# A change to a kernel

A Trainium2 kernel in raw Bass. Each change is traced through the code before it is run; then its result is given, and at the end why.

## The inputs

From the reference program:

~~~python
D_MODEL = 2048
BATCH = 1
SEQ = 256
DEPTH = 2
N_A_LAYERS = DEPTH // 2
N_B_LAYERS = DEPTH - N_A_LAYERS
HEAD_DIM = 128
ROT_DIM = HEAD_DIM // 4
ROPE_THETA = 500000.0
NORM_EPS = 1e-6
NEG_INF = -1e30
A_PATTERNS = ((128, 1), (512, 4), (2048, 16))
N_A_GROUPS = len(A_PATTERNS)
A_HEADS = 8
A_GROUP_WIDTH = A_HEADS * HEAD_DIM
A_QKV_WIDTH = N_A_GROUPS * 3 * A_GROUP_WIDTH
BAND_BLOCK = 128
B_HEADS = 8
B_QK_WIDTH = B_HEADS * 2 * HEAD_DIM
B_V_DIM = 2 * HEAD_DIM
B_V_WIDTH = B_HEADS * B_V_DIM
Q_BLOCK = 128
D_FF = 4 * D_MODEL
N_MOD = 6
kernel_name = "yoco_dilated_diffattn_adaln_trunk"
~~~

The reference program's inputs, by name, type and shape:

~~~text
x: float32 [1, 256, 2048]
c: float32 [1, 2048]
positions: int32 [1, 256]
ada_w: float32 [2, 2048, 12288]
ada_b: float32 [2, 12288]
norm_g: float32 [2, 2, 2048]
a_w_qkv: float32 [1, 2048, 9216]
a_q_gain: float32 [1, 3, 128]
a_k_gain: float32 [1, 3, 128]
a_w_o: float32 [1, 1024, 2048]
kv_ada_w: float32 [2048, 4096]
kv_ada_b: float32 [4096]
kv_norm_g: float32 [2048]
kv_w_k: float32 [2048, 2048]
kv_w_v: float32 [2048, 2048]
kv_k_gain: float32 [2, 128]
b_w_q: float32 [1, 2048, 2048]
b_q_gain: float32 [1, 2, 128]
b_lambda: float32 [1, 4, 128]
b_subln_g: float32 [1, 256]
b_w_o: float32 [1, 2048, 2048]
mlp_w1: float32 [2, 2048, 8192]
mlp_w2: float32 [2, 8192, 2048]
~~~

## The kernel

This version passes the check below. Parts that the changes do not touch are left out, as marked.

~~~python
import math
from contextlib import ExitStack
import numpy as np
import concourse.bass as bass
from concourse import mybir
P = 128
SEQ = 256
T = SEQ // P
D = 2048
KT = D // P
NC = 512
PK = 2
# ... lines 13 to 17 left out
GROUPS = 3
# ... lines 19 to 26 left out
MAPS = 4
# ... lines 28 to 72 left out
def trunk(nc, gate_rows, x_in, vecs_in, pos_in, gain_rot_in, gain_cols_in, subg_in, lamb_in, ada_in, bias_cols_in, w_in, out):
    ctx = ExitStack()
    with ctx:
# ... lines 76 to 210 left out
        def _(sp):
# ... lines 212 to 260 left out
            for g in range(GROUPS):
                for c in range(0 if g else 2, 6 if g < GROUPS - 1 else 5):
# ... lines 263 to 295 left out
        def _(pe):
# ... lines 297 to 300 left out
            def claim_main(par):
                n[f"ro{par}"].up()
                pe.wait_ge(read_out[par], n[f"ro{par}"].n)
            def gemm(par, pairs, hi, lo, side=None, ready=None):
                claim_main(par)
                for j in range(pairs):
                    n["w"].up()
                    s = (n["w"].n - 1) % SLOTS
                    if ready:
                        ready(j)
                    pe.wait_ge(lo_done, n["w"].n)
                    for k in range(PK):
                        kt = PK * j + k
                        wc = slice(k * NC, (k + 1) * NC)
                        for t in range(T):
                            acc_ps, tc = main[par][t], slice(t * P, (t + 1) * P)
                            pe.matmul(acc_ps[:, :], hi[:, kt, tc], w_hi[:, s, wc], start=(kt == 0), stop=False)
                            pe.matmul(acc_ps[:, :], hi[:, kt, tc], w_lo[:, s, wc], start=False, stop=False)
                            last = pe.matmul(acc_ps[:, :], lo[:, kt, tc], w_hi[:, s, wc], start=False,
                                             stop=(kt == PK * pairs - 1))
                    last.then_inc(mm_done, 1)
                    for step in (side or {}).get(j, ()):
                        step()
            def piece(par, pairs, hi, lo, j, s, tiles):
                for k in range(PK):
                    kt, wc = PK * j + k, cols(k, NC)
                    for t in tiles:
                        acc_ps, tc = main[par][t], cols(t, P)
# ... lines 329 to 345 left out
            def gemm_leave(par, pairs, hi, lo, side=None, units=True):
                claim_main(par)
                for j in range(pairs - HOLD):
                    piece(par, pairs, hi, lo, j, next_piece(), range(T)).then_inc(mm_done, 1)
# ... lines 350 to 352 left out
                for j in range(pairs - HOLD, pairs):
                    held.append((j, next_piece()))
                    last = piece(par, pairs, hi, lo, *held[-1], (0,))
                last.then_inc(tile_done, 1)
                for j, s in held:
                    piece(par, pairs, hi, lo, j, s, (1,)).then_inc(mm_done, 1)
# ... lines 359 to 362 left out
            def gemm_arrive(par):
                claim_main(par)
# ... lines 365 to 367 left out
                for j in range(HOLD):
                    held.append((j, next_piece()))
                    pe.wait_ge(hT_split, made + j + 1)
                    piece(par, PIECES, hT_hi, hT_lo, *held[-1], (0,))
# ... lines 372 to 374 left out
                for j, s in held:
                    pe.wait_ge(hT_split, made + HOLD + j + 1)
                    piece(par, PIECES, hT_hi, hT_lo, j, s, (1,)).then_inc(mm_done, 1)
# ... lines 378 to 381 left out
                for j in range(HOLD, PIECES):
                    s = next_piece()
                    pe.wait_ge(hT_split, made + HOLD + j + 1)
                    piece(par, PIECES, hT_hi, hT_lo, j, s, range(T)).then_inc(mm_done, 1)
            def pair_transposes(b, source):
                for k in range(PK):
                    for t in range(T):
                        at = k * T * P + t * P
                        last = pe.transpose(tr[b][:, at:at + P], source(k, t), ident[:, :])
                return last
            def build(pairs=PIECES, source=None, modulate=True, ahead=4, between=0):
                first, made, made_split = [n["tr0"].n, n["tr1"].n], [0], n["split"].n
                n["split"].up(pairs if modulate else 0)
                def transposes():
                    j = made[0]
                    made[0] += 1
                    claim_tr(j % 2)
                    if source is None:
                        n["staged"].up()
                        pe.wait_ge(staged, n["staged"].n)
                        last = pair_transposes(j % 2, lambda k, t: stx[:, j % 2, (t * PK + k) * P:(t * PK + k + 1) * P])
                    else:
                        last = pair_transposes(j % 2, lambda k, t: source(PK * j + k, t))
                    last.then_inc(hT_full, 1)
                def ready(j):
                    if modulate:
                        pe.wait_ge(hT_split, made_split + j + 1)
                    else:
                        late = between if j >= pairs - 2 else 0
                        pe.wait_ge(tr_free[j % 2], first[j % 2] + j // 2 + 2 + late)
                for _ in range(ahead):
                    transposes()
                return {j: [transposes] for j in range(pairs - ahead)}, ready
            def qk_transposes():
                pe.wait_ge(roped, n["roped"].up())
                for t in range(T):
                    claim_tr(t)
                    for m in range(MAPS):
                        last = pe.transpose(tr[t][:, m * P:(m + 1) * P], sta[:, t, m * P:(m + 1) * P], ident[:, :])
                    last.then_inc(qk_full, 1)
            def scores(m, q0=0):
                def step():
                    if m == 0:
                        for b in range(2):
                            pe.wait_ge(tr_free[b], n[f"tr{b}"].n + 1)
                    pe.wait_ge(sc_free, n["sc"].up())
                    q, k = qT[:, q0 + m, :], kT[:, m, :]
                    pe.matmul(sc[:, 0:P], q[:, 0:P], k[:, 0:P], start=True, stop=True)
                    pe.matmul(sc[:, P:3 * P], q[:, P:2 * P], k[:, :], start=True, stop=True).then_inc(sc_full, 1)
                return step
            def p_transposes(i, m, ready, name):
                def step():
                    pe.wait_ge(ready, n[name].up())
                    claim_tr(i)
                    for c in range(3):
                        last = pe.transpose(tr[i][:, c * P:(c + 1) * P], sm[:, m, c * P:(c + 1) * P], ident[:, :])
                    last.then_inc(pt_full, 1)
                return step
            def pv(i, width, at, v0):
                a, b = ov[:, at:at + width], ov[:, at + width:at + 2 * width]
                pe.matmul(a, pT[:, i, 0:P], vv[:, 0, v0:v0 + width], start=True, stop=True)
                pe.matmul(b, pT[:, i, P:2 * P], vv[:, 0, v0:v0 + width], start=True, stop=False)
                return pe.matmul(b, pT[:, i, 2 * P:3 * P], vv[:, 1, v0:v0 + width], start=False, stop=True)
            def wait_pt(i, later=0):
                pe.wait_ge(tr_free[i], n[f"tr{i}"].n + 1 - later)
            def values_ready(par, back):
                pe.wait_ge(read_out[par], n[f"ro{par}"].n + 1 - back)
            def pv_pair(pair, par, back, later=(0, 0)):
                def step():
                    pe.wait_ge(ov_free, n["ov"].up())
                    values_ready(par, back)
                    for i in range(2):
                        wait_pt(i, later[i])
                        last = pv(i, HD, 2 * HD * i, (2 * pair + i) * HD)
                    last.then_inc(ov_full, 1)
                return step
            def pv_head(h, back, later=0):
                def step():
                    pe.wait_ge(ov_free, n["ov"].up())
                    values_ready(1, back)
                    wait_pt(h, later)
                    pv(h, 2 * HD, 0, h * 2 * HD).then_inc(ov_full, 1)
                return step
            def attn_a(par, back):
# ... lines 466 to 471 stand in the diff
                        {1: pt, 2: [pv_head(0, back)], 4: [pv_head(1, back, back)]})
            def also(side, *others):
                side = {j: list(steps) for j, steps in side.items()}
                for other in others:
                    for j, steps in other.items():
                        side[j] = side.get(j, []) + list(steps)
                return side
            def all_of(*sides):
                for side in sides:
                    for j in sorted(side):
                        for step in side[j]:
                            step()
            head_claim = {}
            def head_transposes(j, source=None):
                def step():
                    claim_tr(j % 2)
                    head_claim[j] = n[f"tr{j % 2}"].n
                    if source is None:
                        pe.wait_ge(staged, n["staged"].up())
                        last = pair_transposes(j % 2, lambda k, t: stx[:, j % 2, (t * PK + k) * P:(t * PK + k + 1) * P])
                    else:
                        last = pair_transposes(j % 2, lambda k, t: source(PK * j + k, t))
                    last.then_inc(hT_full, 1)
                return step
            def first_two(pairs, early, side):
                order = [(c, j) for js in (range(early), range(early, pairs)) for c in range(2) for j in js]
                for i, (c, j) in enumerate(order):
                    if j == 0:
                        claim_main(c)
                    s = next_piece()
                    if c == 0:
                        pe.wait_ge(tr_free[j % 2], head_claim[j] + 1)
                    piece(c, pairs, hT_hi, hT_lo, j, s, range(T)).then_inc(mm_done, 1)
                    for step in side.get(i, ()):
                        step()
            qk = {3: [qk_transposes]}
            pe.sem_inc(mm_done, SLOTS)
            pe.wait_ge(consts, 2)
            pe.wait_ge(vec_in, 16)
            claim_tr(0)
            pe.transpose(tr[0][:, 0:96], cols_in[0:96, :], ident[0:96, 0:96]).then_inc(vec_full, 1)
            def spread_c():
                for q in range(4):
                    for k in range(4):
                        last = pe.matmul(c_banks[q][:, cols(k, P)], c_act[:, 4 * q + k:4 * q + k + 1].to_broadcast([P, P]),
                                         ident[:, :], start=True, stop=True)
                    last.then_inc(c_wide, 1)
            def first_transposes(j):
                claim_tr(j % 2)
                pe.wait_ge(staged, n["staged"].up())
                pair_transposes(j % 2, lambda k, t: stx[:, j % 2, (t * PK + k) * P:(t * PK + k + 1) * P]
                                ).then_inc(hT_full, 1)
            def first_piece(j, part):
                if j == 0 and part < 2:
                    claim_main(1 - part)
                if j == 0 and part == 2:
                    pe.wait_ge(x_sq, 4)
                if part == 0:
                    pe.wait_ge(modulated, j + 1)
                fills, s = divmod(n["w"].n, SLOTS)
                n["w"].up()
                pe.wait_ge(raw_in[s], 16 * (fills + 1))
                banks = (main[1], main[0], (sc, ov))[part]
                for k in range(PK):
                    for t in range(T):
                        last = pe.matmul(banks[t][:, :], stb[:, j % 2, cols(k * T + t, P)], w_raw[:, s, cols(k, NC)],
                                         start=(j == 0 and k == 0), stop=(j == PIECES - 1 and k == PK - 1))
                last.then_inc(mm_done, 1)
            pe.wait_ge(c_ready, 1)
            spread_c()
            for j in range(2):
                first_transposes(j)
            for j in range(PIECES):
                for part in range(3):
                    first_piece(j, part)
                if j + 2 < PIECES:
                    first_transposes(j + 2)
            n["split"].up(PIECES)
# ... lines 550 to 556 stand in the diff
                    gemm(1, *h, side={1: [qk_transposes], 5: [qk_transposes]})
                scores_, values_ = attn_a(0, 1)
                gemm(0, *h, side=also(scores_, qk))
                early = {}
                if last:
                    ahead = attn_a(1, 0)[0]
# ... lines 563 to 569 stand in the diff
                group(g, g == GROUPS - 1)
            scores_, values_ = attn_a(1, 1)
            scores_[3][0]()
            first_two(PIECES // 2, 2, {1: values_[0], 2: values_[1] + values_[2],
                                       3: [head_transposes(2), pv_pair(1, 1, 1, (1, 0))],
                                       4: [head_transposes(3)]})
            gemm(0, PIECES // 2, hT_hi, hT_lo)
            gemm_leave(1, PIECES // 2, hT_hi, hT_lo)
            def mlp(final):
                gemm_arrive(0)
                def block(last=False):
                    first = [n["tr0"].n, n["tr1"].n]
                    def hidden(par):
                        def step():
                            pe.wait_ge(read_out[par], n[f"ro{par}"].n + 1)
                            for kp in range(2):
                                claim_tr(kp)
                                pair_transposes(
                                    kp, lambda k, t: sta[:, t, (PK * kp + k) * P:(PK * kp + k + 1) * P]
                                ).then_inc(mid_full, 1)
                        return step
                    def mid_ready(j):
                        pe.wait_ge(tr_free[j % 2], first[j % 2] + j // 2 + 2)
                    sides = [{2: [hidden(1 - c % 2)]} for c in range(1, 5)]
                    for c in range(1, 4):
                        gemm(c % 2, *h, side=sides[c - 1])
                    gemm(0, PIECES, mid_hi, mid_lo, side=sides[3], ready=mid_ready)
                    for c in range(1, 3):
                        gemm(c % 2, PIECES, mid_hi, mid_lo)
                    if last:
                        gemm_leave(1, PIECES, mid_hi, mid_lo, units=not final)
                    else:
                        gemm(1, PIECES, mid_hi, mid_lo)
                        gemm(0, *h)
                for _ in range(3):
                    block()
                block(True)
            mlp(False)
            gemm_arrive(0)
            for ch in range(1, 4):
                gemm(ch % 2, *h, side=qk)
            kept_split = n["split"].n
            n["split"].up(PIECES)
            gemm(0, *h, side=qk, ready=lambda j: pe.wait_ge(hT_split, kept_split + j + 1))
            gemm(1, *h, side=qk)
            def heads(kt, t):
                return head_out[:, kt // 2, t, (kt % 2) * P:(kt % 2 + 1) * P]
            for u in range(1, 4):
                scores_, values_ = attn_b((u - 1) * MAPS, 1)
                gemm(0, *h, side=scores_)
                last_unit = attn_b(3 * MAPS, 0)
                early = {5: last_unit[0][0], 6: [*last_unit[0][1], head_transposes(0, heads), head_transposes(1, heads)],
                         7: last_unit[0][2]} if u == 3 else {}
                gemm(1, *h, side=also(values_, qk, early))
            def head_done(j):
                def step():
                    pe.wait_ge(ov_free, n["ov"].n + j - 6)
                    head_transposes(j, heads)()
                return step
            scores_, values_ = last_unit
            scores_[3][0]()
            pe.wait_ge(ov_free, n["ov"].n + 1)
            first_two(PIECES, 6, {0: [head_transposes(2, heads), head_transposes(3, heads)],
                                  1: [head_transposes(4, heads), head_transposes(5, heads)],
                                  4: values_[1], 5: [pv_head(0, 0)], 6: [pv_head(1, 1)],
                                  8: [head_done(6)], 9: [head_done(7)]})
            gemm(0, *h)
            gemm_leave(1, *h)
            mlp(True)
        @block.scalar
        def _(act):
            n = Counts()
            def split():
                n["w"].up()
                fills, s = divmod(n["w"].n - 1, SLOTS)
                act.wait_ge(raw_in[s], 16 * (fills + 1))
                act.activation(w_hi[:, s, :], w_raw[:, s, :], ACT.Copy).then_inc(hi_done, 1)
            def chunk(pieces, side=None):
                for j in range(pieces + 1):
                    for step in (side or {}).get(j, ()):
# ... lines 650 to 657 left out
            def qk_stats(par, back=4, places=None):
                def step():
                    ended(back)
                    for t in range(T):
                        for m in range(MAPS):
                            i = t * MAPS + m
                            square = places[t][:, m * P:(m + 1) * P] if places else st_b[:, i * P:(i + 1) * P]
                            last = act.activation(square, main[par][t][:, m * P:(m + 1) * P],
# ... lines 666 to 669 left out
            def qk_scale(par):
                def step():
                    act.wait_ge(rstd_done, n["rstd"].up())
                    act.wait_ge(qk_full, n["qk"].n)
                    for t in range(T):
                        for m in range(MAPS):
                            i = t * MAPS + m
                            last = act.activation(sta[:, t, m * P:(m + 1) * P], main[par][t][:, m * P:(m + 1) * P],
# ... lines 678 to 680 left out
                    act.sem_inc(read_out[par], 1)
                return step
            def move_tile0(dst, first, kinds=1):
                def step():
                    n["qk"].up(2)
                    act.wait_ge(qk_full, n["qk"].n - 1)
# ... lines 687 to 692 left out
            def values(par, back=4):
                def step():
                    ended(back)
                    act.activation(vv[:, 0, :], main[par][0][:, :], ACT.Copy)
                    act.activation(vv[:, 1, :], main[par][1][:, :], ACT.Copy).then_inc(read_out[par], 1)
# ... lines 698 to 717 left out
            def move_pt():
                n["pt"].up(2)
                act.wait_ge(pt_full, n["pt"].n - 1)
# ... lines 721 to 874 left out
            def group(g, last):
                if g:
                    chunk(PIECES, {4: [qk_stats(0), move_pt], 5: [qk_scale(0)], 6: [move_pt], 8: [move_tile0(q4, g)]})
                    chunk(PIECES, {4: [qk_stats(1)], 5: [qk_scale(1)], 8: [move_tile0(k4, GROUPS + g)]})
                    chunk(PIECES, {4: [values(0)]})
                else:
                    chunk(PIECES, {3: [qk_stats(1, 5, unread), qk_scale(1)], 5: [move_tile0(q4, g), qk_stats(0, 6, unread)],
                                   6: [qk_scale(0)], 7: [first_values], 8: [move_tile0(k4, GROUPS + g)]})
                chunk(PIECES, {4: [qk_stats(1)], 5: [qk_scale(1)], 8: [move_tile0(q4, g), exps()]})
                chunk(PIECES, {4: [qk_stats(0), move_pt], 5: [qk_scale(0)], 6: [move_pt],
                               8: [move_tile0(k4, GROUPS + g)]})
                if not last:
                    chunk(PIECES, {4: [values(1)], 8: [exps()]})
            for g in range(GROUPS):
                group(g, g == GROUPS - 1)
            heads = [high(j, None, back=SLOTS) for j in range(PIECES)]
            chunk(PIECES // 2, {3: heads[0:2], 4: [values(1), exps(), move_pt]})
            chunk(PIECES // 2, {2: [move_pt, stage_heads(2)], 3: [heads[2], stage_heads(3)], 4: [heads[3]]})
            for c in range(2):
                chunk(PIECES // 2, {4: [squares_of(c)]})
            def mlp(final, sections):
                chunk(PIECES, arrive([squares_of(2)], sections))
                def block(last=False):
                    def relu(par):
                        def step():
                            ended(4)
                            for t in range(T):
                                last = act.activation(sta[:, t, :], main[par][t][:, :], ACT.Relu)
# ... lines 903 to 906 left out
                            last.then_inc(read_out[par], 1)
# ... lines 908 to 939 left out
            n["ov"].up(4 * GROUPS)
            chunk(PIECES, {4: [qk_stats(0)], 5: [qk_scale(0)], 8: [move_tile0(k4, 6, 2)]})
            for u in range(1, 4):
                chunk(PIECES, {4: [values(1)], 7: [exps_of(0)], 8: [exps_of(1)]})
                chunk(PIECES, {4: [qk_stats(0), move_pt], 5: [qk_scale(0)], 6: [sub_stats],
                               8: [move_tile0(k4, 6, 2), sub_stats]})
            chunk(PIECES, {3: heads[0:2], 4: [values(1), exps_of(0), exps_of(1)], 5: heads[2:4], 6: heads[4:6], 8: [move_pt]})
# ... lines 947 to 951 left out
        def _(dve):
# ... lines 953 to 992 left out
            def invert_rms():
                dve.wait_ge(rms_done, n["rms"].up())
                dve.reciprocal(rstd[:, :], rms[:, :]).then_inc(rstd_done, 1)
            def rope(first, kinds=1):
                def step():
                    dve.wait_ge(scaled, n["scaled"].up())
                    rotary = st_a[:, :].rearrange("p (m e) -> p m e", e=HD)[:, :, 0:ROT]
                    swapped = rotary.rearrange("p m (h e) -> p m h e", h=2)[:, :, ::-1, :]
                    by_kind = rotary.rearrange("p (m c) e -> p m c e", c=kinds)
                    gain = gain_rot[:, first:first + kinds, :].unsqueeze(1)
                    chained(dve.tensor_tensor(by_kind, by_kind,
                                              gain.to_broadcast([P, T * MAPS // kinds, kinds, ROT]), ALU.mult))
                    dve.tensor_tensor(rot[:, 0], rotary, cos8[:, :, :], ALU.mult)
                    chained(dve.tensor_tensor(rot[:, 1].rearrange("p m (h e) -> p m h e", h=2), swapped,
                                              sin8[:, :, :, :], ALU.mult))
                    dve.tensor_tensor(rotary, rot[:, 0], rot[:, 1], ALU.add).then_inc(roped, 1)
                return step
            def move_tile1(dst, first, kinds=1):
                def step():
                    dve.wait_ge(qk_full, n["qk"].up(2))
# ... lines 1013 to 1041 left out
            def move_pt():
                dve.wait_ge(pt_full, n["pt"].up(2))
# ... lines 1044 to 1051 left out
            def merge(quad, pair, den_too=True):
                def step():
                    dve.wait_ge(ov_full, n["ov"].up())
                    if pair == 1 and den_too:
                        chained(dve.tensor_tensor(den[:, quad, :], den[:, quad, :], corr8[:, :], ALU.mult))
                        dve.tensor_tensor(den[:, quad, :], den[:, quad, :], d8[:, :], ALU.add)
                    for i in range(2):
                        for t in range(T):
                            m = 2 * pair + i
                            o = group_out[:, quad * MAPS + m, t, :]
                            last = dve.scalar_tensor_tensor(
                                out=o, in0=o, scalar=corr8[:, 2 * m + t:2 * m + t + 1],
                                in1=ov[:, (i * T + t) * HD:(i * T + t + 1) * HD], op0=ALU.mult, op1=ALU.add)
                    last.then_inc(ov_free, 1)
                return step
# ... lines 1067 to 1097 left out
            def pair(j, keep=False):
# ... lines 1099 to 1171 left out
            def arrive(keep=False, soon=False):
# ... lines 1173 to 1176 left out
                early = [sum_part, leave(0), tile_recip(0), stage_unit(0)]
                if soon:
                    early = [leave(0), sum_part, tile_recip(0), stage_unit(0)]
                side = {0: early if soon else [],
                        2: [*([] if soon else early), units[0], leave(1, 2), *kept[0]],
                        3: [units[1], tile_recip(1), stage_unit(2), *kept[1], counted],
                        4: [units[2], *kept[2], units[3], *kept[3]]}
                for j in range(HOLD, PIECES):
                    side[j + 1] = [pair(j, keep=keep)]
# ... lines 1186 to 1212 left out
            dve.memset(gate_cols[:, :, :], 0.0)
            freq = np.float32(500000.0) ** (-np.arange(0, ROT, 2, dtype=np.float32) / np.float32(ROT))
            for i in range(HALF):
                last = dve.memset(inv_freq[:, i:i + 1], float(freq[i]))
            chained(last)
            dve.wait_ge(vec_full, 1)
            dve.tensor_copy(vec[:, :, :].rearrange("p a b -> p (a b)"), tr[0][:, 0:96]).then_inc(tr_free[0], 1)
            dve.wait_ge(tr_free[0], 2)
            dve.sem_inc(vec_done, 1)
            dve.wait_ge(c_exp, 1)
            chained(dve.tensor_scalar(c_act[:, :], c_act[:, :], 1.0, None, ALU.add))
            chained(dve.reciprocal(c_act[:, :], c_act[:, :]))
            dve.tensor_tensor(c_act[:, :], c_act[:, :], vec[:, V_C, :], ALU.mult).then_inc(c_ready, 1)
            dve.wait_ge(dist_done, 1)
            for g, low_bits in enumerate((3, 15)):
                last = dve.tensor_scalar(residue_i[:, g * P:(g + 1) * P], dist[:, :], low_bits, None, ALU.bitwise_and)
            chained(last)
            dve.tensor_scalar(residue[:, :], residue_i[:, :], 0.0, NEG, ALU.is_gt, ALU.mult).then_inc(residue_done, 1)
            dve.wait_ge(bias_in, 16)
            for section, g in GAIN_OF.items():
                last = dve.scalar_tensor_tensor(out=biasc[:, section, :], in0=biasc[:, section, :], scalar=1.0,
                                                in1=vec[:, V_G + g, :], op0=ALU.add, op1=ALU.mult)
            chained(last)
            for q in range(2, 4):
                dve.wait_ge(c_wide, q + 1)
                dve.tensor_copy(c_row[:, cols(q, NC)], c_banks[q][:, :]).then_inc(c_spread, 1)
            dve.wait_ge(c_spread, 4)
            for free in read_out:
                dve.sem_inc(free, 1)
            def angles():
                dve.wait_ge(small_in, 16 * 2)
                lm = st_a[:, 0:NC].rearrange("p (a b) -> p a b", a=4)
                dve.tensor_tensor_reduce(gate_flat[:, 0:P], lm[:, 0, :], lm[:, 1, :], 1.0, 0.0, ALU.mult, ALU.add, lam[:, 0:1])
                dve.tensor_tensor_reduce(gate_flat[:, P:2 * P], lm[:, 2, :], lm[:, 3, :], 1.0, 0.0, ALU.mult, ALU.add,
                                         lam[:, 1:2]).then_inc(lam_dot, 1)
                chained(dve.tensor_copy(pos_f[:, :], pos_i[:, :]))
                ang, mag = small[:, 0:T * HALF], small[:, T * HALF:2 * T * HALF]
                for t in range(T):
                    last = dve.tensor_scalar(ang[:, t * HALF:(t + 1) * HALF], inv_freq[:, :], pos_f[:, t:t + 1], None, ALU.mult)
                chained(last)
                magic = 1.5 * 2.0 ** 23
                chained(dve.tensor_scalar(turns[:, :], ang, 1.0 / (2 * math.pi), magic, ALU.mult, ALU.add))
                chained(dve.tensor_scalar(turns[:, :], turns[:, :], -magic, None, ALU.add))
                c1 = 6.28125
                c2 = round((2 * math.pi - c1) * 2 ** 20) / 2 ** 20
                for part in (c1, c2, 2 * math.pi - c1 - c2):
                    chained(dve.scalar_tensor_tensor(out=ang, in0=turns[:, :], scalar=-part, in1=ang, op0=ALU.mult,
                                                     op1=ALU.add))
                chained(dve.tensor_scalar(ang, ang, 3.1415925, -3.1415925, ALU.min, ALU.max))
                chained(dve.tensor_scalar(mag, ang, -1.0, None, ALU.mult))
                dve.tensor_tensor(mag, mag, ang, ALU.max).then_inc(trig, 1)
            for j in range(PIECES):
                first_ada(j, 0)
                if j == 0:
                    sum_x()
                else:
                    pair(j - 1)()
                first_ada(j, 1)
                if j == 0:
                    x_recip()
                first_ada(j, 2)
                first_ada(j, 3)
                if j == 0:
                    angles()
                if j == 2:
                    dve.wait_ge(lam_exp, 1)
                    chained(dve.tensor_tensor(lam[:, 4:5], lam[:, 3:4], lam[:, 2:3], ALU.subtract))
                    chained(dve.tensor_scalar(lam[:, 5:6], lam[:, 4:5], -LAM_INIT, None, ALU.add))
            pair(PIECES - 1)()
            dve.sem_inc(lo_done, 3 * PIECES)
            n["w"].up(3 * PIECES)
            n["hT"].up(PIECES + PIECES // 2)
            q4, k4 = qT[:, 0:MAPS, :], kT[:, :, :]
            def invert_den(quad):
                def step():
                    settled()
                    dve.reciprocal(rden[:, quad * 8:(quad + 1) * 8], den[:, quad, :]).then_inc(den_inv, 1)
                return step
            def group(g, last):
                sc4 = [mask_scores(m, masks[:, g, :]) for m in range(MAPS)]
# ... lines 1293 to 1299 stand in the diff
                else:
                    qkv_chunk(2, {3: [invert_rms], 4: [rope(g)], 5: [move_tile1(q4, g), invert_rms],
# ... lines 1302 to 1308 stand in the diff
            dve.wait_ge(consts, 3)
            dve.wait_ge(gain_in, 16 * 3)
            for g in range(GROUPS - 1):
                group(g, False)
            group(GROUPS - 1, True)
            sc4 = [mask_scores(m, masks[:, GROUPS - 1, :]) for m in range(MAPS)]
            lows = [low_of_heads(j) for j in range(PIECES)]
            def all_exps():
                dve.wait_ge(p_done, 2 * MAPS * GROUPS)
            chunk(0, PIECES // 2, {1: [sc4[0]], 2: [sc4[1]], 3: [sc4[2], *lows[0:2]],
                                   4: [sc4[3], running_max(1), all_exps, den_update, move_pt]})
            chunk(1, PIECES // 2, {1: [merge(1, 0, False), merged, move_pt],
                                   2: [merge(1, 1, False), merged, lows[2]], 4: [lows[3]]})
            chunk(2, PIECES // 2, {1: [ada_piece], 2: [update(0, fresh=True)], 3: [ada_piece], 4: [update(1)]})
            chunk(3, PIECES // 2, {4: [update(2)]}, ADA_WO)
            def mlp(ada, first_ada):
                chunk(0, PIECES, arrive(soon=bool(ada)))
                def mid(c):
                    def step():
                        for kp in range(2):
                            dve.wait_ge(mid_full, n["mid"].up())
                            dve.wait_ge(hi_part, n["hi"].up())
                            kt = 4 * c + PK * kp
                            dve.tensor_tensor(mid_lo[:, kt:kt + PK, :],
                                              tr[kp][:, :].rearrange("p (k n) -> p k n", k=PK),
                                              mid_hi[:, kt:kt + PK, :].bitcast(F32),
                                              ALU.subtract).then_inc(tr_free[kp], 1)
                    return step
                def block(i, last=False):
                    sides = [{7: [mid(c - 1)]} for c in range(1, 5)]
                    first = i == 0
                    sides += [{4: [update(c, fresh=first and c == 0)]} for c in range(3)]
                    for c in range(7):
                        chunk(c if first else 8 * (i - 1) + c, PIECES, sides[c], first_ada if first else ada)
                    if not last:
                        chunk(7 if first else 8 * (i - 1) + 7, PIECES, {4: [update(3)]}, first_ada if first else ada)
                for i in range(4):
                    block(i, i == 3)
            mlp(ADA_MLP, ADA_GATE + ADA_FIRST)
            for ch in range(4):
                chunk(ch, PIECES, {4: [invert_rms], 5: [rope(8, 2)],
                                   8: [move_tile1(qT[:, (ch - 1) * MAPS:ch * MAPS, :], 8, 2)]} if ch else
                      arrive(True), ADA_Q)
            causal = [mask_scores(m, masks[:, 3, :]) for m in range(MAPS)]
            kv_ada = [(c - 4, j) for c, j in ADA_Q] + ADA_V
            def section_chunk(ch, side):
                chunk(ch, PIECES, side, kv_ada)
            side = {j + 1: [kept_low(j)] for j in range(PIECES)}
            n["hT"].up(PIECES)
            side[4].append(invert_rms)
            side[5].append(rope(8, 2))
            side[8].append(move_tile1(qT[:, 3 * MAPS:4 * MAPS, :], 8, 2))
            section_chunk(0, side)
            n["p"].up(2 * MAPS * GROUPS)
            section_chunk(1, {4: [invert_rms], 5: [rope(6, 2)], 8: [move_tile1(k4, 6, 2)]})
            for u in range(1, 4):
                side = {4: [causal[0]], 5: [causal[1], negate_max(0)], 6: [causal[2]], 7: [causal[3], negate_max(1)],
                        8: [mix(0)]}
                section_chunk(2 * u, side)
                section_chunk(2 * u + 1, {1: [mix(1)], 4: [move_pt, invert_rms], 5: [rope(6, 2)],
                                          6: [sub_norm(2 * u - 2)], 8: [move_tile1(k4, 6, 2), sub_norm(2 * u - 1)]})
            section_chunk(8, {1: [causal[0]], 2: [causal[1], negate_max(0)], 3: [causal[2], *lows[0:2]],
                              4: [causal[3], negate_max(1)], 5: [*lows[2:4], mix(0)], 6: [*lows[4:6], mix(1)],
                              8: [move_pt]})
            section_chunk(9, {1: [sub_norm(6)], 2: [sub_norm(7)], 4: [lows[6]], 5: [lows[7]]})
            section_chunk(10, {2: [update(0, fresh=True)], 4: [update(1)]})
            section_chunk(11, {4: [update(2)]})
            mlp((), ADA_GATE_B)
            leave(0)()
            leave(1)()
        @block.gpsimd
        def _(pool):
            n = Counts()
            def chained(ins):
                ins.then_inc(seq_g, 1)
                pool.wait_ge(seq_g, n["seq"].up())
            def stage(pairs, source):
                for j in pairs:
                    if n["hT"].n > 1:
                        pool.wait_ge(hT_full, n["hT"].n - 1)
# ... lines 1389 to 1408 left out
            for g in range(1, GROUPS):
# ... lines 1410 to 1437 left out
def kernel(**inputs):
# ... lines 1439 to 1456 left out
    def first_two(rows, early):
        w = rows.reshape(4, -1, P, PK * NC)
        two = [w[c, js] for js in (slice(0, early), slice(early, None)) for c in range(2)]
        return np.concatenate([*two, *w[2:4]]).reshape(-1, PK * NC)
    qkv = f["a_w_qkv"][0].reshape(D, GROUPS, 3, 2, NC)
    stream = []
    for g in range(GROUPS):
# ... lines 1464 to 1500 left out
~~~

## The check

Each version is built for the chip and then run in the instruction-level simulator with its race detector on. The run must end, and the outputs must be finite and agree with the reference within bounds. A version can fail by a data race, a semaphore race, a deadlock, NaN or inf, wrong values, a read of memory that it has not written, or a refusal by the build. The simulator fills memory that was never written with NaN and refuses most reads of bytes that still belong to an earlier tile.

## Change 1, to the kernel above

~~~diff
--- before.py
+++ after.py
@@ -466,6 +466,9 @@
                 pt = [[p_transposes(i, 2 * pair + i, p_done, "p") for i in range(2)] for pair in range(2)]
                 return ({m: [scores(m)] for m in range(MAPS)},
                         {0: pt[0], 1: [pv_pair(0, par, back)], 2: pt[1], 3: [pv_pair(1, par, back)]})
+            def values_late(par):
+                pt, pvs = attn_a(par, 1)[1], [pv_pair(0, par, 1), pv_pair(1, par, 1, (1, 1))]
+                return {0: pt[0], 2: [pvs[0], *pt[2]], 4: [pvs[1]]}
             def attn_b(q0, back):
                 pt = [p_transposes(h, 2 * h, mix_done, "mix") for h in range(2)]
                 return ({m: [scores(m, q0)] for m in range(MAPS)},
@@ -550,7 +553,7 @@
             h = (PIECES, hT_hi, hT_lo)
             def group(g, last):
                 if g:
-                    gemm(1, *h, side=also(attn_a(1, 1)[1], qk))
+                    gemm(1, *h, side=also(values_late(1), qk))
                     gemm(0, *h, side=qk)
                     gemm(1, *h)
                 else:
@@ -563,7 +566,7 @@
                     early = {5: ahead[0],
                              6: [*ahead[1], head_transposes(0), head_transposes(1)],
                              7: ahead[2]}
-                gemm(1, *h, side=also(values_, qk, early))
+                gemm(1, *h, side=also(values_ if last else values_late(0), qk, early))
                 if not last:
                     gemm(0, *h, side=attn_a(1, 1)[0])
             for g in range(GROUPS):
@@ -1293,7 +1296,7 @@
                 def qkv_chunk(c, side):
                     chunk((g, c), PIECES, side, ADA_QKV)
                 if g:
-                    qkv_chunk(0, {4: [move_pt, invert_rms], 5: [rope(g), merge(1, 0)], 6: [move_pt],
+                    qkv_chunk(0, {4: [move_pt, invert_rms], 5: [rope(g)], 6: [move_pt, merge(1, 0)],
                                   7: [merge(1, 1)], 8: [move_tile1(q4, g)]})
                     qkv_chunk(1, {4: [invert_rms], 5: [rope(GROUPS + g)], 8: [move_tile1(k4, GROUPS + g)]})
                     qkv_chunk(2, {})
@@ -1302,7 +1305,9 @@
                                   6: [rope(GROUPS + g)], 8: [move_tile1(k4, GROUPS + g)]})
                 qkv_chunk(3, {4: [invert_rms, sc4[0]], 5: [rope(g), sc4[1]], 6: [sc4[2]], 7: [sc4[3]],
                               8: [move_tile1(q4, g), running_max(0)]})
-                qkv_chunk(4, {4: [move_pt, invert_rms], 5: [rope(GROUPS + g), merge(0, 0)], 6: [move_pt],
+                late = [] if last else [merge(0, 0)]
+                early = [merge(0, 0)] if last else []
+                qkv_chunk(4, {4: [move_pt, invert_rms], 5: [rope(GROUPS + g), *early], 6: [move_pt, *late],
                               7: [merge(0, 1)], 8: [move_tile1(k4, GROUPS + g), *([invert_den(0)] if last else [])]})
                 if not last:
                     qkv_chunk(5, {4: [sc4[0]], 5: [sc4[1]], 6: [sc4[2]], 7: [sc4[3]], 8: [running_max(1)]})
~~~

### Trace

1. The hunks in order.
- PE helper `values_late(par)`: steps at 0 (`pt[0]`), 2 (`pvs[0], *pt[2]`) and 4 (`pvs[1]`). It touches, among others, `sm`, `tr[0]`, `tr[1]`, `pT`, `vv`, `ov`, and the counts `tr0`, `tr1`, `ov`, `p`.
- PE `group`, `g >= 1`, first `gemm(1, ...)`: `attn_a(1, 1)[1]` becomes `values_late(1)`.
- PE `group`, second-quad `gemm(1, ...)`: `values_late(0)` unless `last`.
- DVE chunk 0: `merge(1, 0)` moves from step 5 to step 6, behind `move_pt`.
- DVE chunk 4: `merge(0, 0)` moves likewise unless `last`.

2. Names and shapes. `attn_a(par, 1)[1]` is the dictionary with keys 0, 1, 2, 3, so `pt[0]` and `pt[2]` exist and are the two transpose pairs. The unused `pv_pair` closures at 1 and 3 do nothing, because counts advance only when a step runs. No operand, tile or shape is new.

3. PE order. With `qk = {3: [qk_transposes]}` it was: j0 pt pair 0; j1 pv 0; j2 pt pair 1; j3 pv 1, then qk. It is now: j0 pt pair 0; j2 pv 0, then pt pair 1; j3 qk; j4 pv 1. The one swap is qk before pv 1.

4. Does pv 1 wait for the right release of `tr`? `claim_tr` is left out, but its use shows one count per claim. Let `tr0` stand at N before j0.
- pt pair 0 makes it N+1. pv 0 runs `pe.wait_ge(tr_free[i], n[f"tr{i}"].n + 1 - later)` with later 0, so it waits for N+2, the release of pair 0.
- pt pair 1 makes it N+2. `qk_transposes` claims each t once: N+3.
- pv 1 with `(1, 1)` waits for N+3+1-1 = N+3, the release of pair 1.

Had later stayed 0, the wait would be N+4, the release of qk. The offset 1 matches the single claim in between, for both i = 0 and 1.

5. Can pair 1 overwrite `pT` while pv 0 reads it? ACT and DVE `move_pt` wait on `pt_full`, which `last.then_inc(pt_full, 1)` raises from pair 1's transposes. In the j2 list pv 0 is issued before them. The Trainium skill's page on TensorE states that MATMULs start and end in program order, and a transpose is a MATMUL there, so the increment implies that pv 0 is done. For pv 1 the next writer of `pT` follows a later `p_transposes`, issued behind j4. Both directions are ordered.

6. `vv` under the later pv 1. In chunk 4 (PE second-quad `gemm(1)`), `vv` is next written by `values(1)` at step 4 of the following ACT chunk, after `ended(4)`. The body of `ended` is left out; its use with `main[1]` requires that gemm's last piece, piece 7, which is behind pv 1 at j4. For `values_late(1)`, the next writer is `values(0)` two chunks on, reading a later gemm's bank. On the read side, `values_ready` with back 1 waits for `n["ro"]`, the count the current or previous claim reached: for par 1, `claim_main(1)` has already waited for it; for par 0, it is the claim of the preceding `gemm(0)`, itself behind the read of the v values. So `vv` is filled before pv 0 and kept until pv 1 ends.

7. Deadlock, middle trip `g = 1`, chunk 0, eight pieces. The unseen `chunk` body runs `side.get(j)` inside its loop over pieces.
- ACT step 4 and DVE step 4 take pair 0 (`move_pt`); PE issues it after piece 0.
- DVE step 4 `invert_rms`, ACT step 5 `qk_scale`, DVE step 5 `rope` raise `roped` with no need of pv 0.
- PE j2: pv 0 needs `ov_free` from earlier merges and the release from step 4; then pair 1 is issued.
- ACT step 6 and DVE step 6 `move_pt` release pair 1. DVE then runs `merge(1, 0)`, whose `ov_full` comes from j2.
- PE j3: qk needs `roped` (step 5) and the releases (step 6).
- PE j4: pv 1 needs `ov_free` from `merge(1, 0)`, DVE step 6.
- DVE step 7 `merge(1, 1)` needs pv 1; PE needs piece 4's low part, made before that step.
- Step 8 `move_tile` on both engines needs qk from j3.

Every edge points backward.

8. Would leaving the merge at step 5 have mattered? It would only stall `move_pt`; no cycle, since pv 0 needs step 4 alone. The move is a scheduling match.

9. Slots. `SLOTS` is not printed. While PE stands at j3 it has signalled pieces 0 to 3, because `last.then_inc(mm_done, 1)` precedes the side steps. DVE needs pieces up to 5 prepared to reach step 6, and up to 6 for step 7 with PE signalled through 4: a depth of two suffices. `ended(4)` sits behind four prepared pieces of the next chunk, so the ring is at least four deep.

10. `ov` and DVE state. Here PE writes `ov` in pv 0 and then pv 1, each only after `pe.wait_ge(ov_free, n["ov"].up())`, merged in that order, so counts pair as before and PE and DVE never meet in the bank. `merge` reads `corr8` and `d8`; for the merges of the gemms that now use `values_late`, the next `running_max` is at step 8 of chunk 3 or chunk 5, after step 7 of the merge's chunk. `group_out` slices of pair 0 and pair 1 are disjoint (`quad * MAPS + m`, m = 0, 1 and 2, 3). The `move_pt` now ahead of the merge writes `pT`, which the merge does not touch.

11. First and last trips.
- `g = 0` skips the `if g` branch; chunk 4 uses `late` on DVE and `values_late(0)` on PE together.
- `g = 2` uses `values_late(1)` with the new chunk 0, then keeps `values_` with `early` merge at step 5, so the `head_transposes` at j6 keep their old counts in that gemm.

The conditions agree on both engines.

12. What follows. `scores(0)` waits `tr_free[b] >= n + 1` on both banks, which is the release of qk, the most recent claim; pv 1 takes no claim, so this count is as before.

13. Weighing. No fault appears in the printed lines. The riskiest access is pv 1's read of `pT` behind an extra `tr` claim; `pv_pair(1, par, 1, (1, 1))` closes it with exactly the release of pair 1. Left-out bodies of `claim_tr`, `chunk` and `move_pt` keep some doubt. The forecast is that the version passes.

Verdict before the run: it passes the check (chance of passing: 91 in 100).

### Result

The version passed the check. It also gave the right result on a Trainium2 chip.

## Why change 1 passed

A near version deadlocked:

~~~text
DeadlockException: Deadlock detected!
simulate(): machine quiescent with 65 timeline(s) still parked — deadlock:
  core 0 I-14173: parked on SemWait { wait: SyncWait { sync_type: semaphore, id: 102, ant_name: Some("raw_in2"), wait_mode: sem_ge_imm, wait_value: Some(144), wait_reg: None }, receive_overhead_ns: 8 }
  core 0 I-17254: parked on SemWait { wait: SyncWait { sync_type: semaphore, id: 137, ant_name: Some("ov_full"), wait_mode: sem_ge_imm, wait_value: Some(2), wait_reg: None }, receive_overhead_ns: 7 }
[cut]
~~~

From that version to this one:

~~~diff
--- before.py
+++ after.py
@@ -468,5 +468,5 @@
                         {0: pt[0], 1: [pv_pair(0, par, back)], 2: pt[1], 3: [pv_pair(1, par, back)]})
             def values_late(par):
-                pt, pvs = attn_a(par, 1)[1], [pv_pair(pair, par, 1) for pair in range(2)]
+                pt, pvs = attn_a(par, 1)[1], [pv_pair(0, par, 1), pv_pair(1, par, 1, (1, 1))]
                 return {0: pt[0], 2: [pvs[0], *pt[2]], 4: [pvs[1]]}
             def attn_b(q0, back):
~~~

The easiest break was the release of `tr` that pv 1 waits for. `values_late` puts pv 1 at 4, behind `qk_transposes` at 3, so one more `claim_tr` per bank stands between pair 1's transposes and `wait_pt`. That function waits for `n[f"tr{i}"].n + 1 - later`. With N claims before key 0, the count is N+3 at pv 1. Hence `(1, 1)` asks for N+3, pair 1's release, which both engines' `move_pt` at step 6 should give.

The near version used `later` 0 and asked for N+4, the release of the q/k transposes. On DVE that comes from `move_tile1` at step 8, queued behind `merge(0, 1)` at step 7, which waits for pv 1's `ov_full`. PE waits for step 8, and DVE cannot leave step 7.

The message fits: `ov_full` parked at 2. The first two merges in DVE's program are `merge(0, 0)` and `merge(0, 1)` in chunk 4 of `g = 0`, so 2 is likely the second. The `raw_in2` wait is likely the stalled weight stream. The PE wait is not in the printed part, and the bodies of `claim_tr`, `move_pt` and `move_tile1` are left out. The rule comes from the code: a wait computed from the current claim count, when it is meant for an earlier claim's release, has to subtract the claims made since.

The trace in hindsight. Step 4 decided it: N+3 against N+4, recounted and right. It did not follow N+4 to the cycle through `merge(0, 1)` and `move_tile1`.

Step 8 is false in "pv 0 needs step 4 alone": `pv_pair` also waits for `ov_free` and, through `values_ready`, `read_out`; both are met by earlier work, so its conclusion stands. No run shown here has a merge at step 5 with `values_late`.

Step 6's par 0 argument fits `g >= 1`. At `g = 0` the third part goes to `(sc, ov)` and ACT runs `first_values`, whose body is left out.

Step 9's last inference, that `ended(4)` makes the ring at least four deep, does not follow from the printed lines, since PE can free slots while the next chunk is prepared; its argument needs only the depth of two.

Steps 4, 6, 7 and 9 rest on the unseen `claim_tr`, `ended`, `chunk` and `SLOTS`. The simulator pass settles those doubts for that run; the separate chip run gave the right result.

To carry over. When a consumer moves past another claim of the same buffer, recount its release wait by the claims now in between. Then check whether the later release is queued behind something that waits for that consumer.
